# A change to a kernel

A Trainium2 kernel in Tile. Each change is traced through the code before it is run; then its result is given, and at the end why.

## The inputs

From the reference program:

~~~python
D_MODEL = 1024
BATCH = 1
SEQ = 1024
DEPTH = 1
MLSTM_HEADS = 4
MLSTM_WIDTH = D_MODEL
MLSTM_HEAD_DIM = MLSTM_WIDTH // MLSTM_HEADS
MLSTM_CHUNK = 128
CONV_WIDTH = 4
S5_WIDTH = D_MODEL // 2
S5_GROUP = 16
S5_GROUPS = S5_WIDTH // S5_GROUP
S5_STATE = 64
DT_MIN = 0.001
DT_MAX = 0.1
N_BRANCHES = 2
NORM_EPS = 1e-6
IN_TOTAL = 3 * MLSTM_WIDTH + 2 * MLSTM_HEADS + 2 * S5_WIDTH + N_BRANCHES * D_MODEL
kernel_name = "hybrid_mlstm_s5_gated_block"
_first_inputs = setup_inputs
_narrow_inputs = setup_inputs
~~~

The reference program's inputs, by name, type and shape:

~~~text
x: float32 [1, 1024, 1024]
norm_pre_g: float32 [1, 1024]
w_in: float32 [1, 1024, 6152]
conv_w: float32 [1, 4, 1024]
conv_b: float32 [1, 1024]
w_q: float32 [1, 4, 256, 256]
w_k: float32 [1, 4, 256, 256]
w_v: float32 [1, 4, 256, 256]
b_i: float32 [1, 4]
b_f: float32 [1, 4]
head_g: float32 [1, 1024]
skip_a: float32 [1, 1024]
w_a_out: float32 [1, 1024, 1024]
lam_re: float32 [1, 32, 64]
lam_im: float32 [1, 32, 64]
log_dt: float32 [1, 32]
B_re: float32 [1, 32, 64, 16]
B_im: float32 [1, 32, 64, 16]
C_re: float32 [1, 32, 16, 64]
C_im: float32 [1, 32, 16, 64]
D_skip: float32 [1, 32, 16]
w_glu: float32 [1, 512, 512]
b_glu: float32 [1, 512]
w_b_out: float32 [1, 512, 1024]
w_o: float32 [1, 1024, 1024]
norm_post_g: float32 [1, 1024]
~~~

## The kernel

This version passes the check below. Parts that the changes do not touch are left out, as marked.

~~~python
import math
from collections import deque
from contextlib import ExitStack
import concourse.bass as bass
import concourse.tile as tile
from concourse import mybir
from concourse._compat import with_exitstack
from concourse.masks import make_identity
F32 = mybir.dt.float32
F32R = mybir.dt.float32r
I32 = mybir.dt.int32
AF = mybir.ActivationFunctionType
ALU = mybir.AluOpType
PSUM = bass.MemoryType.PSUM
P = 128
L = 1024
D = 1024
KT = D // P
H = 4
DH = 256
NCH = 8
G = 32
GP = 16
NS = 64
NG = 16
TS = 8
DV = DH + 2
EPS = 1e-6
NEG = -1.0e30
OFF_U, OFF_Z, OFF_O, OFF_IF, OFF_UB, OFF_ZB, OFF_G = 0, 1024, 2048, 3072, 3080, 3592, 4104
@with_exitstack
def hybrid_block(ctx, tc, x, norm_pre_g, w_in, conv_w, conv_b, w_q, w_k, w_v, b_i, b_f, head_g,
# ... lines 33 to 36 left out
    V, A, PE, PL, SY = nc.vector, nc.scalar, nc.tensor, nc.gpsimd, nc.sync
    def sbpool(name, bufs=1):
        return tc.tile_pool(name=name, bufs=bufs, reuse_waits="tile")
    main = ctx.enter_context(sbpool("main"))
    wp = ctx.enter_context(sbpool("wp", 2))
    ps = ctx.enter_context(tc.tile_pool(name="ps", bufs=1, space=PSUM))
    def bank():
        return ps.tile([P, 512], F32, tag="pp", bufs=3, name="pp")
    def mbank():
        return ps.tile([P, 512], F32, tag="pm", bufs=5, name="pm")
    dscr = ctx.enter_context(tc.tile_pool(name="dscr", bufs=1, space=bass.MemoryType.DRAM))
    t1_d = dscr.tile([D, L], F32, name="t1_d")
    t2_d = dscr.tile([D, L], F32, name="t2_d")
    zb_d = dscr.tile([512, L], F32, name="zb_d")
    yg_d = dscr.tile([512, L], F32, name="yg_d")
    gb_d = dscr.tile([D, L], F32, name="gb_d")
    pa_d = dscr.tile([D, L], F32, name="pa_d")
    yh_d = dscr.tile([768, L], F32, name="yh_d")
    yl_d = dscr.tile([768, L], F32, name="yl_d")
    cs_d = dscr.tile([D, L], F32, name="cs_d")
    sz_d = dscr.tile([D, L], F32, name="sz_d")
    so_d = dscr.tile([L, D], F32, name="so_d")
    int_d = dscr.tile([32, P], F32, name="int_d")
    nm_d = dscr.tile([32, P], F32, name="nm_d")
    ident = main.tile([P, P], F32, name="ident")
    make_identity(nc, ident)
    halfm = main.tile([P, 8], F32, name="halfm")
    PL.memset(halfm, -0.5)
    pending = deque()
    def store(dst, src):
        pending.append(lambda: SY.dma_start(dst, src))
    stage2 = []
    def defer(f, n=1):
        stage2.append([n, f])
    def step2():
        old = list(stage2)
        stage2.clear()
        for n, f in old:
            if n > 1:
                stage2.append([n - 1, f])
            else:
                f()
    def flush2():
        while stage2:
            step2()
    def tick():
        while pending:
            pending.popleft()()
    xh = [main.tile([P, L], F32R, tag=f"xh{k}", name=f"xh{k}") for k in range(KT)]
    xl = [main.tile([P, L], F32R, tag=f"xl{k}", name=f"xl{k}") for k in range(KT)]
    def dma_w(parts, kt, ncol):
        step = max(1, 1056 // ncol)
        raws = []
        for k0 in range(0, kt, step):
            n = min(step, kt - k0)
            raw = wp.tile([P, n, ncol], F32, tag="wr", name="wr")
# ... lines 93 to 100 left out
    def split_w(kt, ncol, raws):
        wh = wp.tile([P, kt, ncol], F32R, tag="wh", name="wh")
        wl = wp.tile([P, kt, ncol], F32R, tag="wl", name="wl")
        for k0, n, raw in raws:
            A.activation(wh[:, k0:k0 + n, :], raw, AF.Copy)
            V.tensor_tensor(wl[:, k0:k0 + n, :], raw, wh[:, k0:k0 + n, :].bitcast(F32),
                            op=ALU.subtract)
        return wh, wl
# ... lines 109 to 111 left out
    ready = deque()
    def plan(key, parts, kt, ncol):
        order.append((key, parts, kt, ncol))
    def fetch():
        if order and not raw_q:
            key, parts, kt, ncol = order.popleft()
            raw_q.append((key, kt, ncol, dma_w(parts, kt, ncol)))
    def pump():
        if not ready:
            fetch()
            if raw_q:
                key, kt, ncol, raws = raw_q.popleft()
                ready.append((key, split_w(kt, ncol, raws)))
        pending.append(fetch)
    def take(key, ahead=True):
        pump()
        k, w = ready.popleft()
        assert k == key, (k, key)
        if ahead:
            pump()
        return w
    def win_piece(off, n=256):
        return [w0[:, off:off + n]]
    def dot3(o, lh, ll, rh, rl, k, first, last):
        PE.matmul(o, lh, rh, start=first, stop=False)
        PE.matmul(o, lh, rl, start=False, stop=False)
        PE.matmul(o, ll, rh, start=False, stop=last)
    def proj_cm(o, w, mcol, rh, rl, sl, ks=None, first=True, last=True):
        wh, wl = w
        ks = list(range(len(rh))) if ks is None else ks
        for i, k in enumerate(ks):
            dot3(o, wh[:, i, mcol:mcol + P], wl[:, i, mcol:mcol + P], rh[k][:, sl], rl[k][:, sl], k,
                 first and i == 0, last and i == len(ks) - 1)
    def proj_tm(o, lhs_h, lhs_l, w, c0, n, nk):
        wh, wl = w
        for k in range(nk):
            dot3(o, lhs_h(k), lhs_l(k), wh[:, k, c0:c0 + n], wl[:, k, c0:c0 + n], k, k == 0,
                 k == nk - 1)
    HS = [slice(0, 512), slice(512, 1024)]
    fillers = deque()
    def run(u):
        tick()
        pre, body = u
        if pre:
            pre()
        if fillers and fillers[0][0]:
            fillers[0][0]()
            fillers[0] = (None,) + fillers[0][1:]
        new = len(stage2)
        body()
        fresh = stage2[new:]
        del stage2[new:]
        step2()
        stage2.extend(fresh)
    def fill(n=1):
        for _ in range(n):
            if fillers:
                run(fillers.popleft())
    def unit(body, pre=None):
        return (pre, body)
    for i in range(1):
        plan(("g", i), win_piece(OFF_G + 256 * i), KT, 256)
    for i in range(2):
        plan(("ub", i), win_piece(OFF_UB + 256 * i), KT, 256)
    for i in range(1, 8):
        plan(("g", i), win_piece(OFF_G + 256 * i), KT, 256)
    for i in range(2):
        plan(("zb", i), win_piece(OFF_ZB + 256 * i), KT, 256)
    plan("glu", [w_glu[0]], 4, 512)
    for i in range(2):
        plan(("yb", i), [w_b_out[0][:, 512 * i:512 * i + 512]], 4, 512)
    for h in range(H):
        if h == 0:
            plan(("o", 0), [w0[:, OFF_O:OFF_O + 256], w0[:, OFF_IF:OFF_IF + 8]], KT, 264)
        else:
            plan(("z", h), win_piece(OFF_Z + DH * h), KT, 256)
            plan(("o", h), win_piece(OFF_O + DH * h), KT, 256)
        if h == 0:
            plan(("z", h), win_piece(OFF_Z + DH * h), KT, 256)
        plan(("u", h), win_piece(OFF_U + DH * h), KT, 256)
        plan(("qkv", h), [w_q[0, h], w_k[0, h], w_v[0, h]], 2, 768)
    for i in range(4):
        plan(("ya", i), [w_a_out[0][0:768, 256 * i:256 * i + 256]], 6, 256)
    plan("ya3", [w_a_out[0][768:1024, :]], 2, 1024)
    for i in range(4):
        plan(("wo", i), [w_o[0][:, 256 * i:256 * i + 256]], KT, 256)
    pa = ExitStack()
    gp_ = pa.enter_context(sbpool("gp", 3))
    prep = ExitStack()
    xp = prep.enter_context(sbpool("xp", 8))
    ssx = xp.tile([P, NCH], F32, tag="ssx", bufs=1, name="ssx")
    def load_x(t):
        xt = xp.tile([P, D], F32, tag="xt", name="xt")
        SY.dma_start(xt, x[0, t * P:(t + 1) * P, :])
        return xt
    def norm_x(t, xt):
        s = ssx[:, t:t + 1]
        jk = xp.tile([P, D], F32, tag="junk", bufs=2, name="junk")
        A.activation(jk, xt, AF.Square, accum_out=s)
        PL.tensor_scalar(s, s, 1.0 / D, EPS, op0=ALU.mult, op1=ALU.add)
        PL.tensor_tensor(s, s, halfm[:, 0:1], op=ALU.pow)
        V.tensor_scalar(xt, xt, s, None, op0=ALU.mult)
    def evac_x(hf, k, pt):
        A.activation(xh[k][:, HS[hf]], pt, AF.Copy, scale=gpre[:, k:k + 1])
        V.scalar_tensor_tensor(xl[k][:, HS[hf]], pt, gpre[:, k:k + 1],
                               xh[k][:, HS[hf]].bitcast(F32), op0=ALU.mult, op1=ALU.subtract)
    def trans_x(hf, k, xts):
        pt = mbank()
        for t in range(4):
            PE.transpose(pt[:, t * P:(t + 1) * P], xts[t][:, k * P:(k + 1) * P], ident)
        evac_x(hf, k, pt)
    def spill_tanh(o, dst):
        t = gp_.tile([P, 512], F32, tag="tg", bufs=3, name="tg")
        A.activation(t, o, AF.Tanh, scale=0.5)
        store(dst, t)
    cur = {}
    def g_unit(i, m, hf):
        if m == 0 and hf == 0:
            cur["g"] = take(("g", i))
        o = bank()
        proj_cm(o, cur["g"], m * P, xh, xl, HS[hf])
        ct = 2 * i + m
        dst = (t1_d if ct < 8 else t2_d)[(ct % 8) * P:(ct % 8 + 1) * P, HS[hf]]
        spill_tanh(o, dst)
    def zb_unit(i, m, hf):
        if m == 0 and hf == 0:
            cur["zb"] = take(("zb", i))
        o = bank()
        proj_cm(o, cur["zb"], m * P, xh, xl, HS[hf])
        t = gp_.tile([P, 512], F32, tag="tg", bufs=3, name="tg")
        A.activation(t, o, AF.Tanh, scale=0.5)
        V.scalar_tensor_tensor(t, t, 1.0, o, op0=ALU.add, op1=ALU.mult)
        ct = 2 * i + m
        store(zb_d[ct * P:(ct + 1) * P, HS[hf]], t)
    xts = [load_x(t) for t in range(4)]
    NPAR = 68
    prow = xp.tile([NPAR, P], F32, tag="prow", bufs=1, name="prow")
# ... lines 249 to 257 left out
    par = main.tile([P, NPAR], F32, name="par")
# ... lines 259 to 276 left out
    V.tensor_scalar(bgl, bgl, 0.5, None, op0=ALU.mult)
# ... lines 278 to 291 left out
    def b4k(name, shape, bufs=1, tag=None):
        return sp.tile(list(shape), F32, tag=tag or name, bufs=bufs, name=name)
    def ub_unit(pc, j):
        if j == 0:
            cur["ub"] = take(("ub", pc))
            for q in range(2):
                u0s[2 * pc + q] = b4k("u0", (P, 8, TS, NG), 4)
        o = bank()
        proj_tm(o[:, :256], lambda k: xh[k][:, j::TS], lambda k: xl[k][:, j::TS], cur["ub"], 0, 256,
                KT)
        for q in range(2):
            A.copy(u0s[2 * pc + q][:, :, j, :],
                   o[:, q * P:(q + 1) * P].rearrange("p (g m) -> p g m", m=NG))
    def ut_half(b, hb):
        if hb == 0:
            ut[b] = b4k("ut", (P, 8, P), 4)
        pt = mbank()
        for g in range(4):
            PE.transpose(pt[:, g * P:(g + 1) * P],
                         u0s[b][:, 4 * hb + g].rearrange("p j m -> p (j m)"), ident)
        A.copy(ut[b][:, 4 * hb:4 * hb + 4].rearrange("p g c -> p (g c)"), pt)
    ub_steps = deque((pc, j) for pc in range(2) for j in range(TS))
    def ubstep():
        if ub_steps:
            pc, j = ub_steps.popleft()
            run(unit(lambda: ub_unit(pc, j)))
            if pc and j % 2:
                ut_half(j // 4, j // 2 % 2)
    def small(name, shape=(P, GP)):
        return sp.tile(list(shape), F32, name=name, tag=name)
    prm = sp.tile([GP, 3, P], F32, name="prm", tag="w_i")
# ... lines 323 to 332 left out
    craw = sp.tile([P, 2, 2, P], F32, name="craw", tag="w_r")
# ... lines 334 to 344 left out
    pt = mbank()
# ... lines 346 to 350 left out
    pt = mbank()
# ... lines 352 to 359 left out
    ubstep()
    def tt(o, a, b, op):
        V.tensor_tensor(o, a, b, op=op)
    def mul(o, a, b):
        tt(o, a, b, ALU.mult)
# ... lines 365 to 373 left out
        V.tensor_scalar(w_, k_, 127.0, magic, op0=ALU.add, op1=ALU.add)
        V.tensor_scalar(w_.bitcast(I32), w_.bitcast(I32), 23, None, op0=ALU.logical_shift_left)
# ... lines 376 to 403 left out
    A.activation(hs, rr, AF.Sin, scale=0.5)
# ... lines 405 to 444 left out
    def bc(a, shape):
        return a.to_broadcast(shape)
    ubstep()
    cmul(pw_r[:, :, 2], pw_i[:, :, 2], a_r, a_i, a_r, a_i)
    for lo, n in ((2, 2), (4, 4)):
# ... lines 450 to 487 left out
        for hf in range(2):
# ... lines 489 to 491 left out
        for hf in range(2):
# ... lines 493 to 501 left out
        sh = [P, 4, TS, NG]
# ... lines 503 to 507 left out
        sh = [P, 4, 9, NG]
# ... lines 509 to 531 left out
    def s5_w(b):
        q = st[b]
        wt = b4k("wt", (P, 2, 4, P))
        for ri, w in enumerate(q["w"]):
            pt = mbank()
            for g in range(4):
                PE.transpose(pt[:, g * P:(g + 1) * P], w[:, g].rearrange("p s m -> p (s m)"), ident)
            A.copy(wt[:, ri].rearrange("p g c -> p (g c)"), pt)
        q["wt"] = wt
# ... lines 541 to 578 left out
        V.tensor_tensor_scan(zr, rf, zr, 0.0, op0=ALU.mult, op1=ALU.add)
        V.tensor_tensor_scan(zi, rf, zi, 0.0, op0=ALU.mult, op1=ALU.add)
# ... lines 581 to 614 left out
    def s5_out(b):
        ysb = st[b]["y"]
        yg = b4k("yg", (P, L), 4, "u0")
        for th_ in range(2):
            pt = mbank()
            for t in range(4):
                PE.transpose(pt[:, t * P:(t + 1) * P],
                             ysb[:, 4 * th_ + t].rearrange("p g n -> p (g n)"), ident)
            A.activation(yg.rearrange("p (c t) -> p t c", t=TS)[:, 4 * th_:4 * th_ + 4, :],
                         pt.rearrange("p (t c) -> p t c", t=4), AF.Gelu_apprx_tanh)
        store(yg_d[b * P:(b + 1) * P, :], yg)
# ... lines 626 to 655 left out
    for k in range(4):
        a = gq.tile([P, L], F32, name=f"yg{k}")
        SY.dma_start(a, yg_d[k * P:(k + 1) * P, :])
        hi = gq.tile([P, L], F32R, name=f"ygh{k}")
        lo = gq.tile([P, L], F32R, name=f"ygl{k}")
        A.activation(hi, a, AF.Copy)
        V.tensor_tensor(lo, a, hi.bitcast(F32), op=ALU.subtract)
# ... lines 663 to 665 left out
    ybh = [gq.tile([P, L], F32R, name=f"ybh{k}") for k in range(4)]
    ybl = [gq.tile([P, L], F32R, name=f"ybl{k}") for k in range(4)]
    aux = {}
    def load_aux(key, src):
        t = gq.tile([P, 512], F32, tag="aux", bufs=4, name="aux")
        SY.dma_start(t, src)
        aux[key] = t
    def glu_unit(m, hf):
        if m == 0 and hf == 0:
            cur["glu"] = take("glu")
        zt_ = aux.pop((0, m, hf))
        o = bank()
        proj_cm(o, cur["glu"], m * P, ygh, ygl, HS[hf])
        t = gp_.tile([P, 512], F32, tag="tg", bufs=3, name="tg")
        A.activation(t, o, AF.Tanh, scale=0.5, bias=bgl[:, m:m + 1])
        V.scalar_tensor_tensor(t, t, 1.0, yg[m][:, HS[hf]], op0=ALU.add, op1=ALU.mult)
        mul(t, t, zt_)
        A.activation(ybh[m][:, HS[hf]], t, AF.Copy)
        tt(ybl[m][:, HS[hf]], t, ybh[m][:, HS[hf]].bitcast(F32), ALU.subtract)
    def yb_unit(i, m, hf):
        if m == 0 and hf == 0:
            cur["yb"] = take(("yb", i))
        ct = 4 * i + m
        t2 = aux.pop((1, ct, hf))
        o = bank()
        proj_cm(o, cur["yb"], m * P, ybh, ybl, HS[hf])
        V.scalar_tensor_tensor(t2, t2, 1.0, o, op0=ALU.add, op1=ALU.mult)
        store(gb_d[ct * P:(ct + 1) * P, HS[hf]], t2)
    fill(2)
    tick()
    for hf in range(2):
        for m in range(4):
            fillers.append(unit(lambda m=m, hf=hf: glu_unit(m, hf),
                                lambda m=m, hf=hf: load_aux((0, m, hf), zb_d[m * P:(m + 1) * P, HS[hf]])))
    for i in range(2):
        for hf in range(2):
            for m in range(4):
                ct = 4 * i + m
                fillers.append(unit(lambda i=i, m=m, hf=hf: yb_unit(i, m, hf),
                                    lambda ct=ct, hf=hf: load_aux((1, ct, hf), t2_d[ct * P:(ct + 1) * P, HS[hf]])))
    while fillers:
        fill()
    tick()
    gl.close()
    pa.close()
    hb_ = ExitStack()
    hp = hb_.enter_context(sbpool("hp"))
    def ht(shape, name, bufs, dt_=F32):
        return hp.tile(list(shape), dt_, tag=name, bufs=bufs, name=name)
    def const(shape, name):
        return hp.tile(list(shape), F32, name=name, tag=name)
# ... lines 717 to 719 left out
    tri = const((P, P), "tri")
    PL.memset(tri, 1.0)
    PL.affine_select(tri, tri, pattern=[[1, P]], compare_op=ALU.is_ge, fill=0.0, base=0,
                     channel_multiplier=-1)
    msk = const((P, P), "msk")
    PL.memset(msk, 0.0)
    PL.affine_select(msk, msk, pattern=[[1, P]], compare_op=ALU.is_ge, fill=NEG, base=0,
                     channel_multiplier=-1)
    onc = const((P, 1), "onc")
    PL.memset(onc, 1.0)
    gall = const((P, 8, NCH), "gall")
    so = {}
    def o_unit(h, c):
        if c == 0:
            cur["o"] = take(("o", h))
        n = 264 if h == 0 else 256
        o = bank()
        cs = slice(c * P, (c + 1) * P)
        proj_tm(o[:, :n], lambda k: xh[k][:, cs], lambda k: xl[k][:, cs], cur["o"], 0, n, KT)
        t = ht((P, DH), "sow", 2)
        A.activation(t, o[:, :DH], AF.Tanh, scale=0.5)
        store(so_d[cs, h * DH:(h + 1) * DH], t)
        if h and c == NCH - 1:
            pump()
        if h == 0:
            tt(gall[:, :, c], o[:, 256:264], bif, ALU.add)
    aT = {}
    def gates_1():
        ig, fx = gall[:, 0:4, :].rearrange("p h c -> p (h c)"), gall[:, 4:8, :].rearrange("p h c -> p (h c)")
        ab, e, z, z2, pl, lf = (const((P, 32), n) for n in ("g_ab", "g_e", "g_z", "g_z2", "g_pl", "g_lf"))
        V.scalar_tensor_tensor(ab, fx, -1.0, fx, op0=ALU.mult, op1=ALU.max)
        A.activation(e, ab, AF.Exp, scale=-1.0)
        V.tensor_scalar(z, e, 2.0, None, op0=ALU.add)
        V.reciprocal(z, z)
# ... lines 754 to 760 left out
        V.tensor_scalar(lf, fx, 0.0, None, op0=ALU.min)
        V.scalar_tensor_tensor(lf, pl, -2.0, lf, op0=ALU.mult, op1=ALU.add)
        aT["lf"], aT["ig"] = lf, ig
    def gates_2():
        lf, ig = aT["lf"], aT["ig"]
        pb = mbank()
        PE.matmul(pb[:, 0:32], tri, lf, start=True, stop=True)
        b_t, a_t = const((P, 32), "g_b"), const((P, 32), "g_a")
        A.copy(b_t, pb[:, 0:32])
        tt(a_t, ig, b_t, ALU.subtract)
        aT["a"], aT["b"] = a_t, b_t
    def gates_3():
        lf, a_t = aT["lf"], aT["a"]
        p2 = mbank()
        PE.transpose(p2[:32, :P], a_t, ident)
        cm = ht((32, P), "hr", 5)
        at_ = ht((32, P), "hr", 5)
        V.tensor_copy(at_, p2[:32, :P])
        V.tensor_tensor_scan(cm, at_, at_, NEG, op0=ALU.max, op1=ALU.max)
        aT["cm"] = cm
    def gates_4():
        lf, cm = aT["lf"], aT["cm"]
        p3 = mbank()
        PE.transpose(p3[:1, 0:32], cm[:, P - 1:P], ident[:32, :32])
        p4 = mbank()
        PE.matmul(p4[:1, 0:32], onc, lf, start=True, stop=True)
        rows = const((1, 3, 32), "g_rows")
        V.tensor_copy(rows[:, 0, :], p3[:1, 0:32])
        V.tensor_copy(rows[:, 1, :], p4[:1, 0:32])
        PL.memset(rows[:, 2, :], NEG)
        for h in range(H):
            s = slice(8 * h, 8 * h + 7)
            V.tensor_tensor_scan(rows[:, 2, 8 * h + 1:8 * h + 8], rows[:, 0, s], rows[:, 1, s], NEG,
                                 op0=ALU.max, op1=ALU.add)
        aT["rows"] = rows
    def gates_5():
        rows, cm, b_t = aT["rows"], aT["cm"], aT["b"]
        p5 = mbank()
        PE.matmul(p5[:32, 0:1], rows[:, 2, :], onc[0:1, :], start=True, stop=True)
        mp = const((32, 1), "g_mp")
        V.tensor_copy(mp, p5[:32, 0:1])
        M = ht((32, P), "hr", 5)
        V.tensor_scalar(M, cm, mp, None, op0=ALU.max)
        it = ht((32, P), "hr", 5)
        A.activation(it, M, AF.Exp, scale=-1.0, bias=mp)
        SY.dma_start(int_d, it)
        nm = ht((32, P), "hr", 5)
        V.tensor_scalar(nm, M, -1.0, None, op0=ALU.mult)
        SY.dma_start(nm_d, nm)
        aT["M"] = M
    def gates_6():
        M, b_t = aT["M"], aT["b"]
        p6 = mbank()
        PE.transpose(p6[:, 0:32], M, ident[:32, :32])
        eb = const((P, 32), "g_eb")
        tt(eb, p6[:, 0:32], b_t, ALU.add)
        A.activation(eb, eb, AF.Exp, scale=-1.0)
        aT["E"] = eb
    dts, its = {}, {}
    def decay_load(h, q):
        r0 = 8 * h + 4 * q
        d_ = ht((P, 4, P), "dec", 3)
        SY.dma_start(d_, nm_d[r0:r0 + 4, :].partition_broadcast(P))
        i_ = ht((P, 4, P), "int", 3)
        SY.dma_start(i_, int_d[r0:r0 + 4, :].partition_broadcast(P))
        dts[h, q], its[h, q] = d_, i_
    def decay(h, q):
        r0 = 8 * h + 4 * q
        d_ = dts[h, q]
        tt(d_, d_, bc(msk.unsqueeze(1), [P, 4, P]), ALU.add)
        for c in range(4):
            A.activation(d_[:, c, :], d_[:, c, :], AF.Exp, bias=aT["a"][:, r0 + c:r0 + c + 1])
    csk, szt, uhl, chl = {}, {}, {}, {}
    halo = {}
    def u_unit(h, m, hf):
        if m == 0 and hf == 0:
            cur["u"] = take(("u", h), h == 0)
        o = bank()
        proj_cm(o, cur["u"], m * P, xh, xl, HS[hf])
        ct = 2 * h + m
        hi, lo = ht((P, 512), "hlh", 6, F32R), ht((P, 512), "hll", 6, F32R)
        A.activation(hi, o, AF.Copy)
        tt(lo, o, hi.bitcast(F32), ALU.subtract)
        uhl[h, m, hf] = (hi, lo)
        acc = ht((P, 512), "t2k", 5)
        A.activation(acc, o, AF.Identity, scale=cw[:, 3, ct:ct + 1], bias=cb[:, ct:ct + 1])
        if hf == 0:
            hl_ = ht((P, 4), "halo", 4)
            V.tensor_copy(hl_[:, 0:3], o[:, 509:512])
            halo[h, m] = hl_
        for j in (2, 1, 0):
            s = 3 - j
            V.scalar_tensor_tensor(acc[:, s:], o[:, :512 - s], cw[:, j, ct:ct + 1], acc[:, s:],
                                   op0=ALU.mult, op1=ALU.add)
            if hf == 1:
                V.scalar_tensor_tensor(acc[:, :s], halo[h, m][:, 3 - s:3], cw[:, j, ct:ct + 1],
                                       acc[:, :s], op0=ALU.mult, op1=ALU.add)
        defer(lambda: u_act(h, m, hf, acc), 2 if m and hf else 1)
    def u_act(h, m, hf, acc):
        ct = 2 * h + m
        t = ht((P, 512), "t2k", 5)
        A.activation(t, acc, AF.Tanh, scale=0.5)
        V.scalar_tensor_tensor(acc, t, 1.0, acc, op0=ALU.add, op1=ALU.mult)
        hi, lo = ht((P, 512), "hlh", 6, F32R), ht((P, 512), "hll", 6, F32R)
        A.activation(hi, acc, AF.Copy)
        tt(lo, acc, hi.bitcast(F32), ALU.subtract)
        chl[h, m, hf] = (hi, lo)
        cs_ = ht((P, 512), "t2k", 5)
        PL.tensor_scalar(cs_, acc, sk[:, ct:ct + 1], 0.0, op0=ALU.mult, op1=ALU.add)
        store(cs_d[ct * P:(ct + 1) * P, HS[hf]], cs_)
    def z_unit(h, m, hf):
        if m == 0 and hf == 0:
            cur["z"] = take(("z", h))
        o = bank()
        proj_cm(o, cur["z"], m * P, xh, xl, HS[hf])
        t = ht((P, 512), "t2k", 5)
        A.activation(t, o, AF.Tanh, scale=0.5)
        V.scalar_tensor_tensor(t, t, 1.0, o, op0=ALU.add, op1=ALU.mult)
        ct = 2 * h + m
        store(sz_d[ct * P:(ct + 1) * P, HS[hf]], t)
    qt, kt, vt = {}, {}, {}
    def v_unit(h, hf):
        if hf == 0:
            cur["qkv"] = take(("qkv", h), False)
        w = cur["qkv"]
        v_ = ht((P, 4, DV), "v", 2)
        PL.memset(v_[:, :, DH:DH + 1], 1.0)
        PL.memset(v_[:, :, DH + 1:DV], 0.0)
        for c in range(4):
            o = bank()
            cs = slice(c * P, (c + 1) * P)
            proj_tm(o[:, :DH], lambda k: uhl[h, k, hf][0][:, cs], lambda k: uhl[h, k, hf][1][:, cs],
                    w, 2 * DH, DH, 2)
            A.copy(v_[:, c, :DH], o[:, :DH])
        vt[h, hf] = v_
        if hf == 1:
            pump()
    def qk_unit(h, hf, which):
        w = cur["qkv"]
        r = ht((P, 2, 512), "qk"[which], 2)
        for m in range(2):
            o = bank()
            proj_cm(o, w, which * DH + m * P, [chl[h, k, hf][0] for k in range(2)],
                    [chl[h, k, hf][1] for k in range(2)], slice(0, 512))
            A.activation(r[:, m, :], o, AF.Copy, scale=0.5 if which == 0 else 0.5 / 16.0)
        (qt if which == 0 else kt)[h, hf] = r
    hst = {}
    def load_so(h, c):
        t = ht((P, DH), "so", 3)
        SY.dma_start(t, so_d[c * P:(c + 1) * P, h * DH:(h + 1) * DH])
        so[h, c] = t
    def load_cz(h, hf):
        for m in range(2):
            ct = 2 * h + m
            for dst, src in ((csk, cs_d), (szt, sz_d)):
                t = ht((P, 512), "cz", 4)
                SY.dma_start(t, src[ct * P:(ct + 1) * P, HS[hf]])
                dst[h, m, hf] = t
    def attn_a(h, c):
        hf, cl = c // 4, c % 4
        sl = slice(cl * P, (cl + 1) * P)
        q_, k_ = qt[h, hf], kt[h, hf]
        d_, i_ = dts[h, hf], its[h, hf]
        sc = mbank()
        for m in range(2):
            PE.matmul(sc[:, :P], k_[:, m, sl], q_[:, m, sl], start=m == 0, stop=m == 1)
        s_ = ht((P, P), "sT", 2)
        mul(s_, sc[:, :P], d_[:, cl, :])
        q2 = None
        if c > 0:
            q2 = ht((P, 2, P), "q2", 2)
            mul(q2, q_[:, :, sl], bc(i_[:, cl, :].unsqueeze(1), [P, 2, P]))
        ks_ = None
        if c < NCH - 1:
            pt = mbank()
            for m in range(2):
                PE.transpose(pt[:, m * P:(m + 1) * P], k_[:, m, sl], ident)
            ks_ = ht((P, DH), "ks", 2)
            A.activation(ks_, pt[:, :DH], AF.Copy, scale=d_[:, cl, P - 1:P])
        hst[h, c] = (s_, q2, ks_)
    ctm = {}
    def attn_b(h, c):
        hf, cl = c // 4, c % 4
        s_, q2, ks_ = hst.pop((h, c))
        v_ = vt[h, hf][:, cl, :]
        r = 8 * h + c
        if c < NCH - 1:
            new = ht((P, 2, DV), "ct", 2)
            for m in range(2):
                pc = mbank()
                PE.matmul(pc[:, :DV], ks_[:, m * P:(m + 1) * P], v_, start=True, stop=True)
                if c == 0:
                    A.copy(new[:, m, :], pc[:, :DV])
                else:
                    V.scalar_tensor_tensor(new[:, m, :], ctm["c"][:, m, :],
                                           its[h, hf][:, cl, P - 1:P], pc[:, :DV], op0=ALU.mult,
                                           op1=ALU.add)
        o = mbank()
        PE.matmul(o[:, :DV], s_, v_, start=True, stop=c == 0)
        if c > 0:
            for m in range(2):
                PE.matmul(o[:, :DV], q2[:, m, :], ctm["c"][:, m, :], start=False, stop=m == 1)
        if c < NCH - 1:
            ctm["c"] = new
        if cl == 0:
            hst["rd"] = ht((P, 4), "rd", 2)
            hst["ss"] = ht((P, 4), "ss", 2)
            hst["hr"] = []
        rd, ss = hst["rd"], hst["ss"]
        V.tensor_scalar(rd[:, cl:cl + 1], o[:, DH:DH + 1], -1.0, aT["E"][:, r:r + 1], op0=ALU.mult,
                        op1=ALU.max)
        tt(rd[:, cl:cl + 1], o[:, DH:DH + 1], rd[:, cl:cl + 1], ALU.max)
        V.reciprocal(rd[:, cl:cl + 1], rd[:, cl:cl + 1])
        hr = ht((P, DH), "hr", 5)
        V.scalar_tensor_tensor(hr, so.pop((h, c)), 1.0, o[:, :DH], op0=ALU.add, op1=ALU.mult)
        jk = ht((P, DH), "jk", 1)
        A.activation(jk, hr, AF.Square, scale=rd[:, cl:cl + 1], accum_out=ss[:, cl:cl + 1])
        hst["hr"].append(hr)
    yh, yl = {}, {}
    def attn_c(h, hf):
        rd, ss, hrs = hst["rd"], hst["ss"], hst["hr"]
        PL.tensor_scalar(ss, ss, 0.25 / DH, EPS, op0=ALU.mult, op1=ALU.add)
        PL.tensor_tensor(ss, ss, halfm[:, 0:4], op=ALU.pow)
        PL.tensor_tensor(ss, ss, rd, op=ALU.mult)
        for c in range(4):
            V.tensor_scalar(hrs[c], hrs[c], ss[:, c:c + 1], None, op0=ALU.mult)
        return hrs
    def attn_d(h, hf, hrs):
        ts_ = []
        for m in range(2):
            ct = 2 * h + m
            pt = mbank()
            for c in range(4):
                PE.transpose(pt[:, c * P:(c + 1) * P], hrs[c][:, m * P:(m + 1) * P], ident)
            t = ht((P, 512), "t2k", 5)
            V.scalar_tensor_tensor(t, pt, hg[:, ct:ct + 1], csk.pop((h, m, hf)), op0=ALU.mult,
                                   op1=ALU.add)
            mul(t, t, szt.pop((h, m, hf)))
            ts_.append(t)
        defer(lambda: attn_e(h, hf, ts_))
    def attn_e(h, hf, ts_):
        outs = []
        for m in range(2):
            ct = 2 * h + m
            if h < H - 1:
                outs.append((ht((P, 512), "t2k", 5, F32R), ts_[m].bitcast(F32R)))
            else:
                outs.append((yh[ct][:, HS[hf]], yl[ct][:, HS[hf]]))
            A.activation(outs[m][0], ts_[m], AF.Copy)
        for m in range(2):
            ct = 2 * h + m
            hi, lo = outs[m]
            tt(lo, ts_[m], hi.bitcast(F32), ALU.subtract)
            if h < H - 1:
                store(yh_d[ct * P:(ct + 1) * P, HS[hf]], hi.bitcast(F32))
                store(yl_d[ct * P:(ct + 1) * P, HS[hf]], lo.bitcast(F32))
    ysteps = deque()
    def alloc_y():
        for k in range(KT):
            yh[k] = main.tile([P, L], F32R, tag=f"xh{k}", name=f"yh{k}")
            yl[k] = main.tile([P, L], F32R, tag=f"xl{k}", name=f"yl{k}")
        ysteps.extend((k, hf) for hf in range(2) for k in range(6))
    def ystep(n):
        for _ in range(min(n, len(ysteps))):
            k, hf = ysteps.popleft()
            SY.dma_start(yh[k][:, HS[hf]].bitcast(F32), yh_d[k * P:(k + 1) * P, HS[hf]])
            SY.dma_start(yl[k][:, HS[hf]].bitcast(F32), yl_d[k * P:(k + 1) * P, HS[hf]])
    yaux = {}
    def ya_pre(ct, hf, pool=None):
        rs = slice(ct * P, (ct + 1) * P)
        pool, a, b, n = (hp, "hlh", "hll", 6) if pool is None else (pool, "ft", "fpa", 5)
        t1 = pool.tile([P, 512], F32, tag=a, bufs=n, name="y_t1")
        SY.dma_start(t1, t1_d[rs, HS[hf]])
        gb = pool.tile([P, 512], F32, tag=b, bufs=n, name="y_gb")
        SY.dma_start(gb, gb_d[rs, HS[hf]])
        yaux[ct, hf] = (t1, gb)
    def ya_unit(i, m, hf):
        if m == 0 and hf == 0:
            cur["ya"] = take(("ya", i), True)
        ct = 2 * i + m
        rs = slice(ct * P, (ct + 1) * P)
        t1, gb = yaux.pop((ct, hf))
        o = bank()
        proj_cm(o, cur["ya"], m * P, yh, yl, HS[hf], ks=list(range(6)))
        V.scalar_tensor_tensor(t1, t1, 1.0, o, op0=ALU.add, op1=ALU.mult)
        V.scalar_tensor_tensor(gb, gb, 0.25, t1, op0=ALU.mult, op1=ALU.add)
        store(pa_d[rs, HS[hf]], gb)
    def proj_units(h):
        us = []
        for hf in range(2):
            for m in range(2):
                us.append(lambda m=m, hf=hf: u_unit(h, m, hf))
        os_ = [lambda c=c: o_unit(h, c) for c in range(NCH)]
        zs = [lambda m=m, hf=hf: z_unit(h, m, hf) for hf in range(2) for m in range(2)]
        return us, os_, zs
    def qkv_units(h):
        r = []
        for hf in range(2):
            r.append(lambda hf=hf: v_unit(h, hf))
            r.append(lambda hf=hf: qk_unit(h, hf, 0))
            r.append(lambda hf=hf: qk_unit(h, hf, 1))
        return r
    us, os_, zs = proj_units(0)
    qs = qkv_units(0)
    for f in os_:
        run(unit(f))
    gates_1()
    seq = [(zs[0], None), (zs[1], gates_2), (zs[2], gates_3), (zs[3], gates_4), (us[0], gates_5),
           (us[1], gates_6), (us[2], None), (qs[0], None), (us[3], None), (qs[1], None),
           (qs[2], lambda: decay(0, 0))]
    for f, g in seq:
        run(unit(f))
        if g:
            g()
        if g is gates_6:
            decay_load(0, 0)
            decay_load(0, 1)
    for h in range(H):
        fillers.extend(unit(f) for f in qs[3:])
        if h < H - 1:
            us, os_, zs = proj_units(h + 1)
            qs = qkv_units(h + 1)
            late = [qs[0], us[3], qs[1], qs[2]]
            mix = zs + os_[:2] + us[:1] + os_[2:4] + us[1:2] + os_[4:] + us[2:3]
            fillers.extend(unit(f) for f in mix)
        else:
            alloc_y()
            late = []
            for i in range(3):
                for hf in range(2):
                    for m in range(2):
                        fillers.append(unit(lambda i=i, m=m, hf=hf: ya_unit(i, m, hf),
                                            lambda ct=2 * i + m, hf=hf: ya_pre(ct, hf)))
        load_so(h, 0)
        load_so(h, 1)
        ystep(3)
        fill(1)
        attn_a(h, 0)
        done = None
        for c in range(NCH):
            if c % 4 == 1:
                load_cz(h, c // 4)
            fill()
            ystep(3)
            if c < NCH - 1:
                attn_a(h, c + 1)
            attn_b(h, c)
            if c < NCH - 2:
                load_so(h, c + 2)
            if c % 4 == 3:
                done = attn_c(h, c // 4)
            if c % 4 == 2 and h < H - 1:
                decay_load(h + 1, c // 4)
            if c == 5 and h < H - 1:
                decay(h + 1, 0)
            if c == 1:
                decay(h, 1)
            if h < H - 1 or c % 2 == 0:
                fill()
            if c == 4:
                attn_d(h, 0, done)
        fill(2)
        attn_d(h, 1, done)
        for f in late:
            run(unit(f))
        while fillers:
            fill()
        tick()
    flush2()
    hb_.close()
    fp = ctx.enter_context(sbpool("fp"))
    gpo = fp.tile([P, D], F32, name="gpo")
# ... lines 1133 to 1135 left out
    def mg_pre(ct, hf):
        rs = slice(ct * P, (ct + 1) * P)
        t1 = fp.tile([P, 512], F32, tag="ft", bufs=5, name="ft")
        SY.dma_start(t1, t1_d[rs, HS[hf]])
        pr = fp.tile([P, 512], F32, tag="fpa", bufs=5, name="fpa")
        SY.dma_start(pr, pa_d[rs, HS[hf]])
        maux[ct, hf] = (t1, pr)
    def mg_unit(ct, hf):
        if ct == 0 and hf == 0:
            cur["ya3"] = take("ya3", False)
        t1, pr = maux.pop((ct, hf))
        o = bank()
        proj_cm(o, cur["ya3"], ct * P, yh, yl, HS[hf], ks=[6, 7])
        V.scalar_tensor_tensor(t1, t1, 1.0, o, op0=ALU.add, op1=ALU.mult)
        tt(t1, t1, pr, ALU.add)
        mh[ct, hf] = fp.tile([P, 512], F32R, name=f"mh{ct}{hf}")
        ml[ct, hf] = fp.tile([P, 512], F32R, name=f"ml{ct}{hf}")
        A.activation(mh[ct, hf], t1, AF.Copy)
        defer(lambda: tt(ml[ct, hf], t1, mh[ct, hf].bitcast(F32), ALU.subtract))
    ob, xres = {}, {}
    sso = fp.tile([P, NCH, 4], F32, name="sso")
    def wo_unit(i, t):
        if t == 0:
            cur["wo"] = take(("wo", i), i > 0)
        if i == 0:
            ob[t] = main.tile([P, D], F32, tag=f"xh{t}", name=f"ob{t}")
            xres[t] = main.tile([P, D], F32, tag=f"xl{t}", name=f"xr{t}")
        if i == 1:
            SY.dma_start(xres[t], x[0, t * P:(t + 1) * P, :])
        hf = t // 4
        sl = slice((t % 4) * P, (t % 4 + 1) * P)
        o = bank()
        proj_tm(o[:, :256], lambda k: mh[k, hf][:, sl], lambda k: ml[k, hf][:, sl], cur["wo"], 0, 256,
                KT)
        cs = slice(256 * i, 256 * (i + 1))
        jk = fp.tile([P, 256], F32, tag="fjk", bufs=2, name="fjk")
        A.activation(jk, o[:, :256], AF.Square, accum_out=sso[:, t, i:i + 1])
        mul(ob[t][:, cs], o[:, :256], gpo[:, cs])
        if i == 3:
            s = fp.tile([P, 1], F32, tag="fs", bufs=4, name="fs")
# ... lines 1176 to 1183 left out
    def mgf(ct, hf):
        fillers.append(unit(lambda: mg_unit(ct, hf), lambda: mg_pre(ct, hf)))
    def yaf(m, hf):
        fillers.append(unit(lambda: ya_unit(3, m, hf), lambda: ya_pre(6 + m, hf, fp)))
# ... lines 1188 to 1196 left out
    for ct in range(5, KT):
        mgf(ct, 0)
    for ct in range(KT):
# ... lines 1200 to 1213 left out
_INS = ["x", "norm_pre_g", "w_in", "conv_w", "conv_b", "w_q", "w_k", "w_v", "b_i", "b_f", "head_g",
        "skip_a", "w_a_out", "lam_re", "lam_im", "log_dt", "B_re", "B_im", "C_re", "C_im", "D_skip",
        "w_glu", "b_glu", "w_b_out", "w_o", "norm_post_g"]
_OUTS = [((1, 1024, 1024), "float32")]
def kernel(**inputs):
# ... lines 1219 to 1225 left out
    for name in _INS:
        a = _np.ascontiguousarray(inputs[name])
        arrays[f"in_{name}_dram"] = a
        args.append(nc.dram_tensor(f"in_{name}_dram", a.shape, _mybir.dt.from_np(a.dtype),
                                   kind="ExternalInput").ap())
    for i, (shape, dtype) in enumerate(_OUTS):
        d = _mybir.dt.from_np(_np.dtype(dtype))
        args.append(nc.dram_tensor(f"out_{i}_dram", shape, d, kind="ExternalOutput").ap())
# ... lines 1234 to 1238 left out
~~~

## The check

Each version is built for the chip and then run in the instruction-level simulator with its race detector on. The run must end, and the outputs must be finite and agree with the reference within bounds. A version can fail by a data race, a semaphore race, a deadlock, NaN or inf, wrong values, a read of memory that it has not written, or a refusal by the build. The simulator fills memory that was never written with NaN and refuses most reads of bytes that still belong to an earlier tile. Tile gives a tile its slot at its first write; tiles of one tag take their slots in the order in which the code first writes them, while other ready work may be reordered; a deadlock over slots is found when the kernel is built. The race detector takes semaphore waits and drains, with what follows from them, as order. Queue order serves between TensorE's matmuls and transposes, except in the row-tile case below; on another engine it does not order a compute instruction's write after an earlier compute instruction's read, whatever the distance. It also counts as data races, when nothing orders them, two engines on one PSUM bank and 32-partition quadrant, reads included; two matmuls from different row tiles of one tiling mode into one bank and quadrant; and two Pool instructions in which different Q7 cores both read or both write the same 16 partitions, the cores being counted from each operand's start partition. A wait on an engine's compute instruction covers its earlier compute instructions. Most reads of SBUF or PSUM bytes last written under another tensor's name are refused, padding included.

## Change 1, to the kernel above

~~~diff
--- before.py
+++ after.py
@@ -184,10 +184,8 @@
         if h == 0:
             plan(("o", 0), [w0[:, OFF_O:OFF_O + 256], w0[:, OFF_IF:OFF_IF + 8]], KT, 264)
         else:
-            plan(("z", h), win_piece(OFF_Z + DH * h), KT, 256)
             plan(("o", h), win_piece(OFF_O + DH * h), KT, 256)
-        if h == 0:
-            plan(("z", h), win_piece(OFF_Z + DH * h), KT, 256)
+        plan(("z", h), win_piece(OFF_Z + DH * h), KT, 256)
         plan(("u", h), win_piece(OFF_U + DH * h), KT, 256)
         plan(("qkv", h), [w_q[0, h], w_k[0, h], w_v[0, h]], 2, 768)
     for i in range(4):
@@ -731,7 +729,7 @@
     so = {}
     def o_unit(h, c):
         if c == 0:
-            cur["o"] = take(("o", h))
+            cur["o"] = take(("o", h), h == 0)
         n = 264 if h == 0 else 256
         o = bank()
         cs = slice(c * P, (c + 1) * P)
@@ -739,8 +737,6 @@
         t = ht((P, DH), "sow", 2)
         A.activation(t, o[:, :DH], AF.Tanh, scale=0.5)
         store(so_d[cs, h * DH:(h + 1) * DH], t)
-        if h and c == NCH - 1:
-            pump()
         if h == 0:
             tt(gall[:, :, c], o[:, 256:264], bif, ALU.add)
     aT = {}
@@ -819,9 +815,9 @@
     dts, its = {}, {}
     def decay_load(h, q):
         r0 = 8 * h + 4 * q
-        d_ = ht((P, 4, P), "dec", 3)
+        d_ = ht((P, 4, P), "dec", 2)
         SY.dma_start(d_, nm_d[r0:r0 + 4, :].partition_broadcast(P))
-        i_ = ht((P, 4, P), "int", 3)
+        i_ = ht((P, 4, P), "int", 2)
         SY.dma_start(i_, int_d[r0:r0 + 4, :].partition_broadcast(P))
         dts[h, q], its[h, q] = d_, i_
     def decay(h, q):
@@ -838,7 +834,7 @@
         o = bank()
         proj_cm(o, cur["u"], m * P, xh, xl, HS[hf])
         ct = 2 * h + m
-        hi, lo = ht((P, 512), "hlh", 6, F32R), ht((P, 512), "hll", 6, F32R)
+        hi, lo = ht((P, 512), "hlh", 5, F32R), ht((P, 512), "hll", 5, F32R)
         A.activation(hi, o, AF.Copy)
         tt(lo, o, hi.bitcast(F32), ALU.subtract)
         uhl[h, m, hf] = (hi, lo)
@@ -861,7 +857,7 @@
         t = ht((P, 512), "t2k", 5)
         A.activation(t, acc, AF.Tanh, scale=0.5)
         V.scalar_tensor_tensor(acc, t, 1.0, acc, op0=ALU.add, op1=ALU.mult)
-        hi, lo = ht((P, 512), "hlh", 6, F32R), ht((P, 512), "hll", 6, F32R)
+        hi, lo = ht((P, 512), "hlh", 5, F32R), ht((P, 512), "hll", 5, F32R)
         A.activation(hi, acc, AF.Copy)
         tt(lo, acc, hi.bitcast(F32), ALU.subtract)
         chl[h, m, hf] = (hi, lo)
@@ -878,32 +874,38 @@
         V.scalar_tensor_tensor(t, t, 1.0, o, op0=ALU.add, op1=ALU.mult)
         ct = 2 * h + m
         store(sz_d[ct * P:(ct + 1) * P, HS[hf]], t)
+        if h and m and hf:
+            pump()
     qt, kt, vt = {}, {}, {}
     def v_unit(h, hf):
         if hf == 0:
             cur["qkv"] = take(("qkv", h), False)
         w = cur["qkv"]
-        v_ = ht((P, 4, DV), "v", 2)
-        PL.memset(v_[:, :, DH:DH + 1], 1.0)
-        PL.memset(v_[:, :, DH + 1:DV], 0.0)
+        vh, vl = ht((P, 4, DV), "vh", 2, F32R), ht((P, 4, DV), "vl", 2, F32R)
+        PL.memset(vh[:, :, DH:DH + 1].bitcast(F32), 1.0)
+        PL.memset(vh[:, :, DH + 1:DV].bitcast(F32), 0.0)
+        PL.memset(vl[:, :, DH:DV].bitcast(F32), 0.0)
         for c in range(4):
             o = bank()
             cs = slice(c * P, (c + 1) * P)
             proj_tm(o[:, :DH], lambda k: uhl[h, k, hf][0][:, cs], lambda k: uhl[h, k, hf][1][:, cs],
                     w, 2 * DH, DH, 2)
-            A.copy(v_[:, c, :DH], o[:, :DH])
-        vt[h, hf] = v_
+            A.activation(vh[:, c, :DH], o[:, :DH], AF.Copy)
+            tt(vl[:, c, :DH], o[:, :DH], vh[:, c, :DH].bitcast(F32), ALU.subtract)
+        vt[h, hf] = (vh, vl)
         if hf == 1:
             pump()
     def qk_unit(h, hf, which):
         w = cur["qkv"]
-        r = ht((P, 2, 512), "qk"[which], 2)
+        r = ht((P, 2, 512), "qk"[which], 1)
         for m in range(2):
             o = bank()
             proj_cm(o, w, which * DH + m * P, [chl[h, k, hf][0] for k in range(2)],
                     [chl[h, k, hf][1] for k in range(2)], slice(0, 512))
             A.activation(r[:, m, :], o, AF.Copy, scale=0.5 if which == 0 else 0.5 / 16.0)
         (qt if which == 0 else kt)[h, hf] = r
+        if which and hf:
+            pump()
     hst = {}
     def load_so(h, c):
         t = ht((P, DH), "so", 3)
@@ -924,44 +926,59 @@
         sc = mbank()
         for m in range(2):
             PE.matmul(sc[:, :P], k_[:, m, sl], q_[:, m, sl], start=m == 0, stop=m == 1)
-        s_ = ht((P, P), "sT", 2)
+        s_, sh, sl_ = ht((P, P), "sT", 1), ht((P, P), "sTh", 2, F32R), ht((P, P), "sTl", 2, F32R)
         mul(s_, sc[:, :P], d_[:, cl, :])
-        q2 = None
+        qh = ql = ksh = ksl = None
         if c > 0:
-            q2 = ht((P, 2, P), "q2", 2)
+            q2 = ht((P, 2, P), "q2", 1)
+            qh, ql = ht((P, 2, P), "q2h", 2, F32R), ht((P, 2, P), "q2l", 2, F32R)
             mul(q2, q_[:, :, sl], bc(i_[:, cl, :].unsqueeze(1), [P, 2, P]))
-        ks_ = None
+        A.activation(sh, s_, AF.Copy)
         if c < NCH - 1:
             pt = mbank()
             for m in range(2):
                 PE.transpose(pt[:, m * P:(m + 1) * P], k_[:, m, sl], ident)
-            ks_ = ht((P, DH), "ks", 2)
-            A.activation(ks_, pt[:, :DH], AF.Copy, scale=d_[:, cl, P - 1:P])
-        hst[h, c] = (s_, q2, ks_)
+            ksh, ksl = ht((P, DH), "ksh", 2, F32R), ht((P, DH), "ksl", 2, F32R)
+            A.activation(ksh, pt[:, :DH], AF.Copy, scale=d_[:, cl, P - 1:P])
+        if c > 0:
+            A.activation(qh, q2, AF.Copy)
+        tt(sl_, s_, sh.bitcast(F32), ALU.subtract)
+        if c < NCH - 1:
+            V.scalar_tensor_tensor(ksl, pt[:, :DH], d_[:, cl, P - 1:P], ksh.bitcast(F32),
+                                   op0=ALU.mult, op1=ALU.subtract)
+        if c > 0:
+            tt(ql, q2, qh.bitcast(F32), ALU.subtract)
+        hst[h, c] = (sh, sl_, qh, ql, ksh, ksl)
     ctm = {}
     def attn_b(h, c):
         hf, cl = c // 4, c % 4
-        s_, q2, ks_ = hst.pop((h, c))
-        v_ = vt[h, hf][:, cl, :]
+        sh, sl_, qh, ql, ksh, ksl = hst.pop((h, c))
+        vh, vl = vt[h, hf][0][:, cl, :], vt[h, hf][1][:, cl, :]
         r = 8 * h + c
+        if c == 0:
+            ctm["f"] = ht((P, 2, DV), "ct", 1)
+        cf = ctm["f"]
         if c < NCH - 1:
-            new = ht((P, 2, DV), "ct", 2)
             for m in range(2):
                 pc = mbank()
-                PE.matmul(pc[:, :DV], ks_[:, m * P:(m + 1) * P], v_, start=True, stop=True)
+                ms = slice(m * P, (m + 1) * P)
+                dot3(pc[:, :DV], ksh[:, ms], ksl[:, ms], vh, vl, 0, True, True)
                 if c == 0:
-                    A.copy(new[:, m, :], pc[:, :DV])
+                    A.copy(cf[:, m, :], pc[:, :DV])
                 else:
-                    V.scalar_tensor_tensor(new[:, m, :], ctm["c"][:, m, :],
-                                           its[h, hf][:, cl, P - 1:P], pc[:, :DV], op0=ALU.mult,
-                                           op1=ALU.add)
+                    V.scalar_tensor_tensor(cf[:, m, :], cf[:, m, :], its[h, hf][:, cl, P - 1:P],
+                                           pc[:, :DV], op0=ALU.mult, op1=ALU.add)
         o = mbank()
-        PE.matmul(o[:, :DV], s_, v_, start=True, stop=c == 0)
+        dot3(o[:, :DV], sh, sl_, vh, vl, 0, True, c == 0)
         if c > 0:
+            ch_, cl_ = ctm["hl"]
             for m in range(2):
-                PE.matmul(o[:, :DV], q2[:, m, :], ctm["c"][:, m, :], start=False, stop=m == 1)
+                dot3(o[:, :DV], qh[:, m, :], ql[:, m, :], ch_[:, m, :], cl_[:, m, :], 0, False, m == 1)
         if c < NCH - 1:
-            ctm["c"] = new
+            ch_, cl_ = ht((P, 2, DV), "cth", 1, F32R), ht((P, 2, DV), "ctl", 1, F32R)
+            A.activation(ch_, cf, AF.Copy)
+            tt(cl_, cf, ch_.bitcast(F32), ALU.subtract)
+            ctm["hl"] = (ch_, cl_)
         if cl == 0:
             hst["rd"] = ht((P, 4), "rd", 2)
             hst["ss"] = ht((P, 4), "ss", 2)
@@ -972,9 +989,9 @@
         tt(rd[:, cl:cl + 1], o[:, DH:DH + 1], rd[:, cl:cl + 1], ALU.max)
         V.reciprocal(rd[:, cl:cl + 1], rd[:, cl:cl + 1])
         hr = ht((P, DH), "hr", 5)
-        V.scalar_tensor_tensor(hr, so.pop((h, c)), 1.0, o[:, :DH], op0=ALU.add, op1=ALU.mult)
-        jk = ht((P, DH), "jk", 1)
-        A.activation(jk, hr, AF.Square, scale=rd[:, cl:cl + 1], accum_out=ss[:, cl:cl + 1])
+        sg = so.pop((h, c))
+        V.scalar_tensor_tensor(hr, sg, 1.0, o[:, :DH], op0=ALU.add, op1=ALU.mult)
+        A.activation(sg, hr, AF.Square, scale=rd[:, cl:cl + 1], accum_out=ss[:, cl:cl + 1])
         hst["hr"].append(hr)
     yh, yl = {}, {}
     def attn_c(h, hf):
@@ -1028,7 +1045,7 @@
     yaux = {}
     def ya_pre(ct, hf, pool=None):
         rs = slice(ct * P, (ct + 1) * P)
-        pool, a, b, n = (hp, "hlh", "hll", 6) if pool is None else (pool, "ft", "fpa", 5)
+        pool, a, b, n = (hp, "hlh", "hll", 5) if pool is None else (pool, "ft", "fpa", 5)
         t1 = pool.tile([P, 512], F32, tag=a, bufs=n, name="y_t1")
         SY.dma_start(t1, t1_d[rs, HS[hf]])
         gb = pool.tile([P, 512], F32, tag=b, bufs=n, name="y_gb")
@@ -1036,7 +1053,7 @@
         yaux[ct, hf] = (t1, gb)
     def ya_unit(i, m, hf):
         if m == 0 and hf == 0:
-            cur["ya"] = take(("ya", i), True)
+            cur["ya"] = take(("ya", i), i > 0)
         ct = 2 * i + m
         rs = slice(ct * P, (ct + 1) * P)
         t1, gb = yaux.pop((ct, hf))
@@ -1076,13 +1093,16 @@
             decay_load(0, 0)
             decay_load(0, 1)
     for h in range(H):
-        fillers.extend(unit(f) for f in qs[3:])
+        fillers.append(unit(qs[3]))
+        qk1 = [unit(f) for f in qs[4:]]
         if h < H - 1:
             us, os_, zs = proj_units(h + 1)
             qs = qkv_units(h + 1)
             late = [qs[0], us[3], qs[1], qs[2]]
-            mix = zs + os_[:2] + us[:1] + os_[2:4] + us[1:2] + os_[4:] + us[2:3]
+            mix = os_ + [zs[0], zs[1], us[0], zs[2], us[1], zs[3], us[2]]
             fillers.extend(unit(f) for f in mix)
+            for f in reversed(qk1):
+                fillers.insert(6, f)
         else:
             alloc_y()
             late = []
@@ -1091,6 +1111,8 @@
                     for m in range(2):
                         fillers.append(unit(lambda i=i, m=m, hf=hf: ya_unit(i, m, hf),
                                             lambda ct=2 * i + m, hf=hf: ya_pre(ct, hf)))
+            for f in reversed(qk1):
+                fillers.insert(5, f)
         load_so(h, 0)
         load_so(h, 1)
         ystep(3)
@@ -1109,13 +1131,15 @@
                 load_so(h, c + 2)
             if c % 4 == 3:
                 done = attn_c(h, c // 4)
-            if c % 4 == 2 and h < H - 1:
+            if c % 4 == 3 and h < H - 1:
                 decay_load(h + 1, c // 4)
             if c == 5 and h < H - 1:
                 decay(h + 1, 0)
             if c == 1:
                 decay(h, 1)
-            if h < H - 1 or c % 2 == 0:
+            if c == 2:
+                fill(2)
+            elif h < H - 1 or c % 2 == 0:
                 fill()
             if c == 4:
                 attn_d(h, 0, done)
~~~

### Trace

1. The hunks in order.
 - Plan: for h>0 the order becomes o, z, u, qkv.
 - `o_unit`: takes ahead only for h==0, and its pump at c==7 goes.
 - `decay_load`: tags "dec" and "int" go from 3 slots to 2.
 - `u_unit`, `u_act`: "hlh" and "hll" go from 6 to 5.
 - `z_unit`: pumps after its last unit for h>0.
 - `v_unit`: "v" becomes "vh" and "vl", F32R, 2 slots each.
 - `qk_unit`: "q" and "k" go to 1 slot, with a pump after the last.
 - `attn_a`: hi/lo pairs sTh/sTl, q2h/q2l, ksh/ksl; "sT" and "q2" get 1 slot.
 - `attn_b`: `dot3`, state "ct" in place with 1 slot, "cth"/"ctl" with 1 slot each; "jk" is replaced by the spent `so` tile.
 - `ya_pre`, `ya_unit`: 5 slots; no take-ahead at i==0.
 - Driver: a new filler order, qk1 inserted at index 6 (h<3) or 5 (h==3), `decay_load` at c%4==3, and `fill(2)` at c==2.

2. Weights "wh"/"wl" have 2 slots. Can a split need a slot whose readers come later? For head 0, `v_unit(0,1)` pumps and o1 enters u0's slot, all u0 units being done. `take(("o", 1), False)` adds nothing. The second qk1 unit pumps z1 into qkv0's slot after the last read of qkv0. zs[0] takes z1 and pumps u1 into o1's slot, with all eight o units run. zs[3] pumps qkv1 into z1's slot. At head 3 `v_unit` pumps ya0, qk1 pumps ya1 and the take of ya1 pumps ya2 into ya0's slot. The keys match the plan order, so the assert holds and no wait is circular.

3. "q"/"k" with one slot, h<3. Fillers are v, os0..os4, qk, qk, os5..7, zs0, zs1, us0, zs2, us1, zs3, us2. Before the loop v runs; c=0 runs os0 and os1; c=1 os2 and os3; c=2 os4. Then `attn_a(h, 3)` makes the last read of the first half, and `fill(2)` writes the second half. `attn_a(h, 4)` comes at c=3. At h=3, c=0 runs two fillers, c=1 one and c=2 one, so the two qk units again fall in `fill(2)`. The one slot suffices.

4. "dec"/"int" with 2 slots: `decay_load(h + 1, 0)` at c=3 follows `attn_b(h, 3)`, the last reader of `its[h, 0]`. The load at c=7 follows `attn_b(h, 7)`. `decay(h + 1, 0)` at c=5 has its load. That count closes.

5. "hlh" with 5 slots, head h+1: us0 writes U00, zs2's deferred act C00, us1 U10, zs3's act C10, us2 U01: five live. `v_unit` with hf=0 frees U00 and U10, then C01 is written, and us3 makes five again. C11 follows the qk pair, whose reads free C00 and C10. Head 0 also peaks at five.

6. "t2k" with 5 slots: at c=4 zs0 leaves a stored tile and `attn_d` adds two. At c=5 the tick frees zs0's tile, zs1 adds one, and `attn_e` adds two: five. After the loop, us2's act and the second `attn_d` share a step: the accumulator, two `ts_` and a temporary make four. The skip tile follows, and once the accumulator is released the two `hi` tiles make five. It fits.

7. New operands. `vh` columns 256 and 257 and `vl` columns 256 and 257 are memset, and columns 0..255 are written per chunk, so `dot3` finds all 258 columns written. A product has N=258, under the 512 columns the Trainium skill gives for one bank. Each subtract or `scalar_tensor_tensor` has one PSUM tensor input. GpSimd touches only SBUF here. `ctm["hl"]` is replaced after the matmuls that read the old pair, so one slot serves. `sg` has been read before the Square overwrites it.

8. Space per partition: "dec"/"int" −4096, "hlh"/"hll" −4096, v +8256, q/k −8192, sT +1536, q2 +3072, ks +2048, state +2064, jk −1024. The sum is −432+100 = −332 bytes, so no growth.

9. The last head reorders the ya units too. Are their operands loaded in time? `alloc_y()` makes new `yh[k]` and `yl[k]` on the tags of xh and xl, and queues `ysteps.extend((k, hf) for hf in range(2) for k in range(6))`. Only `ystep` writes k=0..5. Before the loop `ystep(3)` issues (0,0), (1,0), (2,0). `fill(1)` then runs `v_unit(3, 1)`.

10. The list at h=3 is now v, ya0, ya1, ya2, ya3, qk, qk, ya4 and so on, because `fillers.insert(5, f)` counts v as index 0. At c=0 the loop runs `fill()` and only after it `ystep(3)`. That `fill()` is therefore `ya_unit(0, 0, 0)`.

11. Its body is `proj_cm(o, cur["ya"], m * P, yh, yl, HS[hf], ks=list(range(6)))`, which reads `yh[0]` to `yh[5]` and `yl[0]` to `yl[5]`, columns 0..511. At that point k=3, 4, 5 have no write at all under the names yh3..yh5 and yl3..yl5. Their DMAs, (3,0), (4,0), (5,0), are issued by the `ystep(3)` after the matmuls.

12. Could another line fill them first? In the old order the fills before ya0 were v, qk and qk, so ya0 fell at c=1, after six ysteps. `attn_e` writes only ct=6 and 7 at h=3. `alloc_y` writes nothing, and the earlier heads stored to `yh_d` in DRAM, not to these tiles. Tracking dependencies by code order makes the later DMA a write after the read and does not move it ahead. The bytes in those slots are those of xh3..xh5 and xl3..xl5. Nothing closes this.

13. Later ya units: ya1 ends c=0 with six ysteps done, so its hf=0 half is complete. ya2, hf=1, runs at c=1 before that trip's `ystep(3)`, when the six hf=1 steps have not begun. It reads unwritten halves of all six pairs. ya3 at c=2 has only k=0..2 of that half. The fault is repeated.

14. Left out: `dma_w`, `wo_unit`, `gates_1` and `kernel` in part; none of them writes yh3..yh5. The weight, slot and space counts hold. The certain fault, on any schedule that keeps the code's dependencies, is the read of yh/yl tiles before their first write. The forecast is a refused read of memory that is unwritten or still holds the xh/xl tiles. A deadlock or a build refusal over a tile read without a slot is the less likely form of the same fault.

Verdict before the run: it reads memory that it has not written, or goes out of bounds (chance of passing: 4 in 100).

### Result

The version read memory that it had not written, or went out of bounds.

~~~text
RuntimeError: Attempt to read data for sbuf tensor yh3_8102 (id: 981) accessed memory that's potentially conflicting with
  - xh3_91 (line 85, id: 11)
~~~

## Trying a fix

Steps 10 to 12 found it: `yh3_8102` is the `yh[3]` that `ya_unit(0, 0, 0)` reads before any write, its bytes still `xh3_91`'s. Step 13's `hf=1` halves slip likewise. With the loop's `ystep(3)` kept, at least nine ysteps are needed before c=0; moving the qk pair would break step 3's count.

~~~diff
--- before.py
+++ after.py
@@ -1116,5 +1116,5 @@
         load_so(h, 0)
         load_so(h, 1)
-        ystep(3)
+        ystep(9)
         fill(1)
         attn_a(h, 0)
~~~

Nine ysteps before `fill(1)` complete the first halves before ya0; the `ystep(3)` at c=0 completes all twelve before ya2 at c=1. The xh and xl readers end with `us[3]` in head 2's late units, and the last `yh_d` and `yl_d` stores are issued there too, so the earlier loads wait on nothing later. Space and slots stay the same. The remaining risk is a fault in the new arithmetic or filler order that the refusal hid. Chance of passing: 90 in 100.

The patched version passed the check.

The run confirms that nine ysteps before the loop and three at c=0 remove the refusal and expose no second fault in the check; a chip was not run. The patch cures the fault and keeps every part of the change. It gives up the old spread of the loads. Of the nine, ya0 alone needs six; the other three are there for ya2, which has twelve before it only together with the loop's `ystep(3)` at c=0.

## Why change 1 failed

The deciding rule, from the check, is that most reads of bytes still belonging to an earlier tile are refused. Before the change v, qk, qk came first: ya0 ran at c = 1 after six steps, and the first hf = 1 unit at c = 2 after twelve. A chip (not run) would be harmed too: by the code the load is traced after the matmul, so the product would use old x columns and spoil `pa_d`.

The trace in hindsight. Steps 9 to 11 decided it and hold.

Step 7, "Each subtract or `scalar_tensor_tensor` has one PSUM tensor input", is false. `tt(ql, q2, qh.bitcast(F32), ALU.subtract)` and those for `sl_` and `cl_` have none, so the true bound is at most one.

Step 8, "−432+100 = −332 bytes", is false: the listed terms sum to −432 and no printed shape supplies 100.

Step 13's repeat at ya2 and ya3 recounts correctly (six, then nine steps done). The patched version lacks it, with twelve done before ya2. The result settles step 14's doubt: the build gave a program.

To carry over. When filler units are reordered around loads issued a few per trip, recount for the first unit of each half how many loads precede it in code order, especially where its tiles reuse another tile's tag.
